# A change to a kernel

A Trainium2 kernel in Tile. Each change is traced through the code before it is run; then its result is given, and at the end why.

## The inputs

From the reference program:

~~~python
D_MODEL = 1024
BATCH = 1
SEQ = 256
DEPTH = 1
HEAD_DIM = 64
FOX_HEADS = 8
NSA_HEADS = 8
NSA_KV_HEADS = 2
CMP_BLOCK = 32
CMP_STRIDE = 16
CMP_HIDDEN = 256
SLC_BLOCK = 64
SLC_TOPK = 16
WINDOW = 512
Q_BLOCK = 128
N_GROUPS = 4
EXPERTS_PER_GROUP = 4
N_EXPERTS = N_GROUPS * EXPERTS_PER_GROUP
TOP_K_IN_GROUP = 2
D_EXPERT = 512
RMS_EPS = 1e-6
NEG_INF = -1e30
FORCE_SCORE = 1e4
FOX_W = FOX_HEADS * HEAD_DIM
NSA_W = NSA_HEADS * HEAD_DIM
NSA_KV_W = NSA_KV_HEADS * HEAD_DIM
IN_COLS = (FOX_W, FOX_W, FOX_W, FOX_HEADS,
           NSA_W, NSA_KV_W, NSA_KV_W, NSA_KV_W, NSA_KV_W, NSA_KV_W, NSA_KV_W, 3 * NSA_HEADS,
           D_MODEL, D_MODEL)
D_IN = sum(IN_COLS)
kernel_name = "hybrid_fox_nsa_hiermoe_block"
_drawn_inputs = setup_inputs
def setup_inputs(seed: int = 0) -> dict:
    key = jax.random.key(seed)
    ks = jax.random.split(key, 26)
    L = DEPTH
    def nrm(k, shape, scale):
        return jax.random.normal(k, shape, jnp.float32) * scale
    def gain(k, shape):
        return 1.0 + 0.02 * jax.random.normal(k, shape, jnp.float32)
    cmp_in = CMP_BLOCK * HEAD_DIM
    return {
        "x": nrm(ks[0], (BATCH, SEQ, D_MODEL), 1.0),
        "norm_mix_g": gain(ks[1], (L, D_MODEL)),
        "w_in": nrm(ks[2], (L, D_MODEL, D_IN), D_MODEL ** -0.5),
        "b_forget": jnp.linspace(1.0, 6.0, FOX_HEADS, dtype=jnp.float32)[None, :] + nrm(ks[3], (L, FOX_HEADS), 0.1),
        "fox_q_g": gain(ks[4], (L, HEAD_DIM)),
        "fox_k_g": gain(ks[5], (L, HEAD_DIM)),
        "nsa_q_g": gain(ks[6], (L, HEAD_DIM)),
        "nsa_k_g": gain(ks[7], (L, HEAD_DIM)),
        "cmp_k_w1": nrm(ks[8], (L, cmp_in, CMP_HIDDEN), cmp_in ** -0.5),
        "cmp_k_w2": nrm(ks[9], (L, CMP_HIDDEN, HEAD_DIM), CMP_HIDDEN ** -0.5),
        "cmp_k_pos": nrm(ks[10], (L, CMP_BLOCK, HEAD_DIM), 0.1),
        "cmp_v_w1": nrm(ks[11], (L, cmp_in, CMP_HIDDEN), cmp_in ** -0.5),
        "cmp_v_w2": nrm(ks[12], (L, CMP_HIDDEN, HEAD_DIM), CMP_HIDDEN ** -0.5),
        "cmp_v_pos": nrm(ks[13], (L, CMP_BLOCK, HEAD_DIM), 0.1),
        "w_fox_up": nrm(ks[14], (L, FOX_W, D_MODEL), FOX_W ** -0.5),
        "w_nsa_up": nrm(ks[15], (L, NSA_W, D_MODEL), NSA_W ** -0.5),
        "w_out": nrm(ks[16], (L, D_MODEL, D_MODEL), D_MODEL ** -0.5),
        "norm_ffn_g": gain(ks[17], (L, D_MODEL)),
        "w_group": nrm(ks[18], (L, D_MODEL, N_GROUPS), D_MODEL ** -0.5),
        "b_group": nrm(ks[19], (L, N_GROUPS), 0.01),
        "w_router": nrm(ks[20], (L, D_MODEL, N_EXPERTS), D_MODEL ** -0.5),
        "b_router": nrm(ks[21], (L, N_EXPERTS), 0.01),
        "w_gate": nrm(ks[22], (L, N_EXPERTS, D_MODEL, D_EXPERT), D_MODEL ** -0.5),
        "w_up": nrm(ks[23], (L, N_EXPERTS, D_MODEL, D_EXPERT), D_MODEL ** -0.5),
        "w_down": nrm(ks[24], (L, N_EXPERTS, D_EXPERT, D_MODEL), D_EXPERT ** -0.5),
    }
def setup_inputs(seed=0):
    import zlib
    import numpy as np
    out = dict(_drawn_inputs(seed))
    spreads = {}
    factors = {'norm_mix_g': 5.052,
     'fox_q_g': 8.0,
     'fox_k_g': 8.0,
     'nsa_q_g': 8.0,
     'nsa_k_g': 8.0,
     'cmp_k_pos': 5.161,
     'b_group': 46.36,
     'b_router': 55.927,
     'cmp_v_pos': 8.0,
     'norm_ffn_g': 8.0}
    for name, (base, spread) in spreads.items():
        noise = np.random.default_rng([zlib.crc32(name.encode()), seed]).standard_normal(out[name].shape)
        drawn = base * np.exp(spread * noise) if base else spread * noise
        out[name] = __import__('jax').numpy.asarray(drawn.astype(out[name].dtype))
    for name, factor in factors.items():
        out[name] = (out[name] * factor).astype(out[name].dtype)
    return out
~~~

## The kernel

This version passes the check below. Parts that the changes do not touch are left out, as marked.

~~~python
from contextlib import ExitStack
import concourse.bass as bass
import concourse.tile as tile
from concourse import mybir
from concourse.masks import make_identity
from concourse._compat import with_exitstack
F32 = mybir.dt.float32
F32R = mybir.dt.float32r
BF16 = mybir.dt.bfloat16
I32 = mybir.dt.int32
AF = mybir.ActivationFunctionType
ALU = mybir.AluOpType
# ... lines 13 to 16 left out
S = 256
D = 1024
# ... lines 19 to 23 left out
C_FQ, C_FK, C_FV, C_FF, C_NQ, C_KC, C_KW, C_GA, C_GB = 0, 512, 1024, 1536, 1544, 2056, 2568, 2848, 3872
@with_exitstack
def block_kernel(ctx, tc, a, out, dbg=None):
    nc = tc.nc
    V, A, G, T = nc.vector, nc.scalar, nc.gpsimd, nc.tensor
    stages = [ctx.enter_context(ExitStack()) for _ in range(7)]
    keep = ctx.enter_context(tc.tile_pool(name="keep", bufs=1))
    ps = ctx.enter_context(tc.tile_pool(name="ps", bufs=1, space=PSUM))
    names = {"o": ["o0"], "tp": ["tp0", "tp1"], "s": ["s0", "s1"], "z": ["z0", "z1", "z2"]}
    mws = [ctx.enter_context(tc.tile_pool(name="mw0", bufs=1, side="right"))]
# ... lines 34 to 40 left out
    wk = stages[1].enter_context(tc.tile_pool(name="wk", bufs=2, reuse_waits="tile"))
    def bank(shape, kind, dt=F32):
        tag = names[kind].pop(0)
        names[kind].append(tag)
# ... lines 45 to 54 left out
    g_mix, g_ffn = gT[:, 0:8], gT[:, 8:16]
# ... lines 56 to 60 left out
    def add_slots(pool, n):
        for _ in range(n):
            slots_.append((pool, f"m{len(slots_)}"))
    def load_expert(i):
        pr, m, c, e = i // 12, i // 4 % 3, i // 2 % 2, i % 2
        j, fine = i - sum(l < i for l in LATE), False
        if i in LATE:
            w = (wk, rt, lw)[LATE.index(i)].tile([128, 4, 512], F32, name="wl", tag=("gh", "yy", "wl")[LATE.index(i)])
        else:
# ... lines 70 to 72 left out
            if j < FINE:
                first.append(w)
        src = a[("w_gate", "w_up", "w_down")[m]][0, 2 * pr + e].rearrange("(k p) n -> p k n", p=128)
        src = src[:, c * 4:c * 4 + 4] if m < 2 else src[:, :, c * 512:c * 512 + 512]
        if i >= 90:
            rest.append((w, src))
# ... lines 79 to 87 left out
        tiles.setdefault((2 * pr + e, m), {})[c] = w
    def rsqrt(y, v, n, nm):
        u = at.tile([128, 32], F32, name="rs_u", bufs=2)
        P = v.shape[0]
        V.tensor_scalar(y.bitcast(I32), v.bitcast(I32), -0.5, float(0x5f3759df), op0=ALU.mult, op1=ALU.add)
        for _ in range(3):
            V.scalar_tensor_tensor(u[:P, :n], y, -0.5, y, op0=ALU.mult, op1=ALU.mult)
            V.tensor_tensor(u[:P, :n], u[:P, :n], v, op=ALU.mult)
            V.scalar_tensor_tensor(y, u[:P, :n], 1.5, y, op0=ALU.add, op1=ALU.mult)
    def rms_ops(r):
        v, y, u, v4, v16 = (r[:, i:i + 1] for i in range(5))
        nw = [lambda w=w: V.scalar_tensor_tensor(u, y, w, y, op0=ALU.mult, op1=ALU.mult) for w in (v, v4, v16)]
        ny = lambda: V.scalar_tensor_tensor(y, u, 3.0, y, op0=ALU.subtract, op1=ALU.mult)
# ... lines 101 to 103 left out
    def split(Ht, Lt, src, eng=None):
        A.activation(Ht, src, AF.Copy)
        (eng or V).tensor_tensor(Lt, src, Ht.bitcast(F32), op=ALU.subtract)
# ... lines 107 to 114 left out
    line = []
    done_ = {"load": 0, "hi": 0, "lo": 0, "half": 0}
    def next_of(what):
        i = done_[what]
        done_[what] += 1
        return line[i] if i < len(line) else None
    def load(n=1):
        for _ in range(n):
            P = next_of("load")
            if P:
                P["raw"] = raw_of()
                nc.sync.dma_start(out=P["raw"], in_=P["ap"])
    def hi():
        P = next_of("hi")
        if P:
            P["H"] = piece_of("wH")
            A.activation(P["H"], P["raw"], AF.Copy)
    def lo(eng=None):
        P = next_of("lo")
        if P:
            P["L"] = piece_of("wL")
            (eng or V).tensor_tensor(P["L"], P["raw"], P["H"].bitcast(F32), op=ALU.subtract)
    def go():
# ... lines 138 to 144 stand in the diff
            def f(t, P):
                if k0 == 0:
                    p.append(bank([128, 512], "z"))
                ts = slice(t * 128, t * 128 + 128)
                for k in (k0, k0 + 1):
                    T.matmul(p[t], hH[k // 4][:, k % 4, ts], P["H"][:, k - k0], start=(k == 0), stop=False)
                    T.matmul(p[t], hH[k // 4][:, k % 4, ts], P["L"][:, k - k0], start=False, stop=False)
                    T.matmul(p[t], hL[k // 4][:, k % 4, ts], P["H"][:, k - k0], start=False, stop=(k == 7))
# ... lines 153 to 155 left out
        for k0 in range(0, 8, 2):
            line.append({"ap": w_in[:, k0:k0 + 2, c0:c0 + 512], "mm": mm(k0)})
    def col_chunk(ap, K, rH, rL, done):
        p = []
        def mm(k0):
            def f(jj, P):
                if k0 == 0:
                    p.append(bank([128, 2, 256], "z"))
                for k in (k0, k0 + 1):
                    for j in (2 * jj, 2 * jj + 1):
                        o = p[jj][:, j % 2]
                        cs = slice(j * 128, j * 128 + 128)
                        T.matmul(o, P["H"][:, k - k0, cs], rH[k // 4][:, k % 4], start=(k == 0 and j % 2 == 0), stop=False, skip_group_check=True)
                        T.matmul(o, P["H"][:, k - k0, cs], rL[k // 4][:, k % 4], start=False, stop=False, skip_group_check=True)
                        T.matmul(o, P["L"][:, k - k0, cs], rH[k // 4][:, k % 4], start=False, stop=(k == K - 1), skip_group_check=True)
# ... lines 171 to 173 left out
        for k0 in range(0, K, 2):
            line.append({"ap": ap[:, k0:k0 + 2], "mm": mm(k0)})
    hH = [pool.tile([128, 4, S], F32R, name="hH", tag="hH") for pool in (act0, act)]
    hL = [pool.tile([128, 4, S], F32R, name="hL", tag="hL") for pool in (act0, act)]
# ... lines 178 to 188 left out
    with tc.manual_schedule():
# ... lines 190 to 192 left out
        WA = []
        for k in range(0, 8, 2):
            r = raw_of()
            Ht = piece_of("wH")
# ... lines 197 to 199 left out
            WA.append((Ht, r))
        rawB = []
        for i in range(2):
            r = spare[2 + i].rearrange("p a n -> p (a n)")[:, 0:1152].rearrange("p (k n) -> p k n", k=4)
            for c0, c1, c in ((C_KW, C_KW + 280, 0), (C_FF, C_FF + 8, 280)):
                nc.sync.dma_start(out=r[:, :, c:c + c1 - c0], in_=w_in[:, 4 * i:4 * i + 4, c0:c1])
            rawB.append(r)
        make_identity(nc, ident)
        G.iota(dist, pattern=[[-1, 256]], base=128, channel_multiplier=1, allow_small_or_imprecise_dtypes=True)
        dcmp = at.tile([128, 2, 16], F32, name="dcmp")
        G.iota(dcmp, pattern=[[128, 2], [-16, 16]], base=-31, channel_multiplier=1, allow_small_or_imprecise_dtypes=True)
        selv = at.tile([128, 8], F32, name="selv")
        for i in range(4):
            G.iota(selv[32 * i:32 * i + 32], pattern=[[-3, 8]], base=0, channel_multiplier=1, allow_small_or_imprecise_dtypes=True)
        hm = at.tile([128, 8], F32, name="hm")
        G.iota(hm, pattern=[[-16, 8]], base=0, channel_multiplier=1, allow_small_or_imprecise_dtypes=True)
        slot = keep.tile([128, CAP], F32, name="slot")
        G.iota(slot, pattern=[[1, CAP]], base=-1000, channel_multiplier=0, allow_small_or_imprecise_dtypes=True)
        pmc = at.tile([128, 128], F32, name="pmc")
        G.iota(pmc, pattern=[[1, 128]], base=0, channel_multiplier=-1, allow_small_or_imprecise_dtypes=True)
# ... lines 220 to 229 left out
        wr = keep.tile([128, 8, 20], F32, name="wr")
        nc.sync.dma_start(out=wr[:, :, 0:4], in_=a["w_group"][0].rearrange("(k p) n -> p k n", p=128))
        nc.sync.dma_start(out=wr[:, :, 4:20], in_=a["w_router"][0].rearrange("(k p) n -> p k n", p=128))
# ... lines 233 to 244 left out
        A.activation(gT, p[:, :16], AF.Copy)
# ... lines 246 to 251 left out
        def norm(src, k, ts):
            A.activation(hH[k // 4][:, k % 4, ts], src, AF.Copy, scale=g_mix[:, k:k + 1])
            V.scalar_tensor_tensor(hL[k // 4][:, k % 4, ts], src, g_mix[:, k:k + 1], hH[k // 4][:, k % 4, ts].bitcast(F32), op0=ALU.mult, op1=ALU.subtract)
        def mmA(k, t):
            (Ht, _), Lt = WA[k // 2], LA[k // 2]
            ts = slice(t * 128, t * 128 + 128)
            T.matmul(pA[t], hH[k // 4][:, k % 4, ts], Ht[:, k % 2], start=(k == 0), stop=False)
            T.matmul(pA[t], hH[k // 4][:, k % 4, ts], Lt[:, k % 2], start=False, stop=False)
            T.matmul(pA[t], hL[k // 4][:, k % 4, ts], Ht[:, k % 2], start=False, stop=(k == 7))
        LA = [piece_of("wL")]
        tl = [slice(t * 128, t * 128 + 128) for t in range(2)]
# ... lines 263 to 269 left out
        for k in range(2):
            norm(h1[k], k, tl[0])
            split(WA[0][0][:, k], LA[0][:, k], WA[0][1][:, k])
# ... lines 273 to 287 left out
        for k in range(2, 8, 2):
# ... lines 289 to 292 left out
            Ht, r = WA[k // 2]
# ... lines 294 to 320 left out
    V.tensor_scalar(cmask, dist, 0.0, BIG, op0=ALU.is_lt, op1=ALU.mult)
# ... lines 322 to 327 left out
    G.tensor_tensor(far, dist, cmask, op=ALU.add)
# ... lines 329 to 331 left out
    V.tensor_scalar(mcmp, dcmp, 0.0, BIG, op0=ALU.is_lt, op1=ALU.mult)
# ... lines 333 to 338 left out
    V.tensor_scalar(selt, selv, 2.5, None, op0=ALU.is_lt)
# ... lines 340 to 346 left out
    V.tensor_scalar(hmt, hm, 15.5, None, op0=ALU.is_lt)
    V.tensor_scalar(hm, hm, -0.5, None, op0=ALU.is_gt)
    V.tensor_tensor(hm, hm, hmt, op=ALU.mult)
    if FULL < CAP:
        V.memset(slot[:, FULL:], -1.0)
    before = keep.tile([128, 128], BF16, name="before")
    V.tensor_scalar(before, pmc, 0.0, None, op0=ALU.is_gt)
# ... lines 354 to 374 left out
    A.activation(rb, p, AF.Copy)
# ... lines 376 to 378 left out
    nqT = at.tile([128, 4, S], F32, name="nqT")
    fqT = at.tile([128, 4, S], F32, name="fqT", tag="e3")
    fkT = at.tile([128, 4, S], F32, name="fkT", tag="e2")
    v_f = at.tile([128, 2, 512], F32, name="v_f")
    tg = [late.tile([128, 8, S], F32, name=f"tg{i}") for i in range(2)]
    oA = [late.tile([128, 4, S], F32R, name=f"oA{i}") for i in range(2)]
    oB = [late.tile([128, 4, S], F32R, name=f"oB{i}") for i in range(2)]
    kSW = at.tile([128, 2, 2, 256], F32, name="kSW")
    order = [i for i in range(96) if i not in LATE]
    bg = []
    bg2 = []
    def spot(n=1):
        for _ in range(n):
            if bg or bg2:
                (bg or bg2).pop(0)()
    def qk_heads(qT, gain):
        st_ = {}
        def squares(t):
            st_["sq"] = wk.tile([128, 8, 64], F32, name="sqq", bufs=1)
# ... lines 398 to 400 left out
        def roots():
            ssf = st_["ss"].rearrange("p t h -> p (t h)")
            V.tensor_scalar(ssf, ssf, 1.0 / 64, EPS, op0=ALU.mult, op1=ALU.add)
            st_["rs"] = wk.tile([128, 2, 8], F32, name="qrs")
            rsqrt(st_["rs"].rearrange("p t h -> p (t h)"), ssf, 16, "q")
        def scaled(t):
            V.tensor_tensor(st_["raw"][t], st_["raw"][t], st_["rs"][:, t, :, None].to_broadcast([128, 8, 64]), op=ALU.mult)
        def turned(t):
# ... lines 409 to 411 left out
            A.activation(qT[:, :, t * 128:t * 128 + 128], p, AF.Copy, scale=gain)
        def done(t, p):
            if t == 0:
                st_["raw"] = [wk.tile([128, 8, 64], F32, name="qraw", bufs=2) for _ in range(2)]
                st_["ss"] = wk.tile([128, 16], F32, name="qss").rearrange("p (t h) -> p t h", t=2)
            A.activation(st_["raw"][t], p.rearrange("p (h d) -> p h d", h=8), AF.Copy, scale=rstd[:, t:t + 1])
            if t == 0:
                bg.append(lambda: squares(0))
            else:
                bg.extend([lambda: (sums(0), squares(1)), nothing, lambda: (sums(1), roots()), lambda: (scaled(0), scaled(1)), nothing,
                           lambda: turned(0), lambda: turned(1)])
        return done
    def nothing():
        pass
    def gate_done(i, hf):
        def done(jj, p):
            g_ = tg[i][:, 4 * hf + 2 * jj:4 * hf + 2 * jj + 2]
            V.tensor_tensor(g_, p, rb[:, None, :].to_broadcast([128, 2, S]), op=ALU.mult)
            bg.append(lambda: A.activation(g_, g_, AF.Tanh, scale=0.5))
        return done
    def fv_done(t, p):
        A.activation(v_f[:, t], p, AF.Copy, scale=rstd[:, t:t + 1])
    def gate_chunk(i, hf):
        c0 = (C_GA, C_GB)[i] + 512 * hf
        col_chunk(w_in[:, :, c0:c0 + 512], 8, hH, hL, gate_done(i, hf))
    def up_done(i, hf):
        def done(jj, p):
            c = slice(4 * hf + 2 * jj, 4 * hf + 2 * jj + 2)
            m = tg[i][:, c]
            V.scalar_tensor_tensor(m, m, 1.0, p, op0=ALU.add, op1=ALU.mult)
            if i == 0:
                V.tensor_tensor(m, m, tg[1][:, c], op=ALU.add)
                split(mixH[hf][:, 2 * jj:2 * jj + 2], mixL[hf][:, 2 * jj:2 * jj + 2], m)
        return done
    def nsa_unit(pr, b):
        g, vb = pr // 2, (v_s, v_w)[b]
        def scores(ps_):
            for t, c in ((0, slice(0, 128)), (1, slice(128, 384))):
                for i in (1, 0):
                    r = slice(64 * i, 64 * i + 64)
                    T.matmul(ps_[i][:, c], nqT[r, pr, t * 128:t * 128 + 128], kSW[r, b, g, 0:128 * (t + 1)], start=True, stop=True)
        return dict(scores=scores, more=[[alibi[:, 2 * pr + i, 128:256], alibi[:, 2 * pr + i]] for i in range(2)],
                    gate=ng[:, :, 2 * pr:2 * pr + 2, 1 + b].rearrange("p t h -> p h t"),
                    vs=[[vb[:, k, g * 64:g * 64 + 64] for k in range(2)]] * 2, first=b == 0, cmp=pr if b else None, out=oB if b else None, pr=pr)
    def fox_unit(pr):
        def scores(ps_):
            for t, c in ((0, slice(0, 128)), (1, slice(128, 384))):
                n, ts = 128 * (t + 1), slice(t * 128, t * 128 + 128)
                rs_ = [(i, slice(64 * i, 64 * i + 64), 2 * pr + i) for i in (1, 0)]
                for i, r, h in rs_:
                    T.matmul(ps_[i][:, c], sel[r, 0, h:h + 1].to_broadcast([64, 128]), pbf[r, 0:n], start=True, stop=False)
                    T.matmul(ps_[i][:, c], pbf[r, ts], sel[r, 1, h:h + 1].to_broadcast([64, n]), start=False, stop=False)
                for i, r, h in rs_:
                    T.matmul(ps_[i][:, c], fqT[r, pr, ts], fkT[r, pr, 0:n], start=False, stop=True)
        return dict(scores=scores, more=[[cmask[:, 128:256], cmask]] * 2, gate=None,
                    vs=[[v_f[:, k, (2 * pr + i) * 64:(2 * pr + i) * 64 + 64] for k in range(2)] for i in range(2)], first=True, cmp=None, out=oA, pr=pr)
    cols = (slice(0, 128), slice(128, 384))
    obank = [None]
    def u_scores(u):
        ps_ = [bank([128, 512], "s") for i in range(2)]
        u["scores"](ps_)
        u["mx"] = wk.tile([128, 2, 2], F32, name="mx", bufs=4)
        u["sm"] = wk.tile([128, 2, 2], F32, name="sm", bufs=4)
        u["sc"] = [wk.tile([128, 384], F32, name="sc", bufs=4) for i in range(2)]
# ... lines 476 to 483 left out
    def u_norm(u):
        V.reciprocal(u["sm"], u["sm"])
        if u["gate"] is not None:
# ... lines 487 to 491 left out
    def u_turn(u):
        u["PT"] = []
        for i in range(2):
            p = bank([128, 384], "tp")
            for j in range(3):
                T.transpose(p[:, 128 * j:128 * j + 128], u["sc"][i][:, 128 * j:128 * j + 128], ident)
            PT = wk.tile([128, 384], F32, name="PT", bufs=4)
            A.activation(PT, p, AF.Copy)
            u["PT"].append(PT)
    def u_av(u):
# ... lines 502 to 518 stand in the diff
    row_chunk(C_FK, qk_heads(fkT, gk_fox))
    row_chunk(C_FV, fv_done)
    gate_chunk(0, 1)
    gate_chunk(1, 0)
    gate_chunk(1, 1)
    for i, nm, oX in ((1, "w_nsa_up", oB), (0, "w_fox_up", oA)):
# ... lines 525 to 530 stand in the diff
        w1t[j] = []
        for kv in range(2):
            r = spare[(4, 1)[j // 2 % 2]][:, kv].rearrange("p (h j f) -> p h j f", h=2, j=2)
            for hf in range(2):
                nc.sync.dma_start(out=r[:, hf], in_=w1[kv][:, j:j + 2, hf])
            w1t[j].append(r)
    with tc.manual_schedule():
        load(2)
        load_w1(0)
        load(2)
        load_w1(2)
        pB = [bank([128, 512], "z") for t in range(2)]
        WB = []
        def splitB(i):
            Ht, Lt = piece_of("wH"), piece_of("wL")
# ... lines 546 to 554 stand in the diff
                    T.matmul(pB[t][:, :288], hL[k // 4][:, k % 4, ts], Hk, start=False, stop=(k == 7))
        cT = spare[2][:, 0].rearrange("p (a k) -> p a k", a=4)
        blkT = spare[3][:, 0].rearrange("p (v j g n) -> p v j g n", v=2, j=16, g=2)
        kdup = spare[2][:, 1].rearrange("p (a e d) -> p a e d", a=8, e=2)
        krf = kraw.rearrange("p b t g d -> p (b t g) d")
        kssf = kss.rearrange("p b t g -> p (b t g)")
        krs = at.tile([128, 8], F32, name="krs")
        sqk = wk.tile([128, 8, 64], F32, name="sqq", bufs=1)
# ... lines 563 to 568 left out
        def blocks(kv):
            for e in range(2):
                r = slice(64 * e, 64 * e + 64)
# ... lines 572 to 574 left out
                V.tensor_tensor(dst, src, posT[r, kv][:, None, None, :].to_broadcast([64, 2, 15, 16]), op=ALU.add)
# ... lines 576 to 589 left out
        hi()
        mmB(2)
        for i in range(2):
            A.activation(cT[:, 2 * i:2 * i + 2], pc[i], AF.Copy)
        hi()
        lo()
        V.memset(blkT[:, :, :, :, 15:16], 0.0)
        mmB(3)
        hi()
        blocks(0)
        lo()
        for t in range(2):
            p, rs1 = pB[t], rstd[:, t:t + 1]
            A.activation(kraw[:, 1, t], p[:, 0:128].rearrange("p (g d) -> p g d", g=2), AF.Copy, scale=rs1)
            A.activation(v_w[:, t], p[:, 128:256], AF.Copy, scale=rs1)
            A.activation(ngate[:, t], p[:, 256:280], AF.Exp, scale=nrstd[:, t:t + 1])
            V.scalar_tensor_tensor(ffr[:, t], p[:, 280:288], rs1, bfo, op0=ALU.mult, op1=ALU.add)
        fe = wk.tile([128, 16], F32, name="fe", bufs=1)
        gjunk = wk.tile([128, 1], F32, name="gjunk", bufs=1)
        fu = wk.tile([128, 16], F32, name="fu", bufs=1)
# ... lines 610 to 612 left out
        def kk_turn(b):
# ... lines 614 to 617 left out
            A.activation(kSW[:, b], p.rearrange("p g t k -> p g (t k)"), AF.Copy, scale=gk_nsa)
        def half_a(*fs):
            go()
            lo()
            load()
            for f in fs:
                f()
        def half_b(*fs):
            go()
            hi()
            for f in fs:
                f()
        def k_sums():
            V.tensor_reduce(kssf, sqk, axis=AX.X, op=ALU.add)
            V.tensor_scalar(kssf, kssf, 1.0 / 64, EPS, op0=ALU.mult, op1=ALU.add)
        def k_scaled():
            for i in range(2):
                V.tensor_tensor(kdup[:, :, i], krf, krs[:, :, None].to_broadcast([128, 8, 64]), op=ALU.mult)
        def f_table():
            V.tensor_scalar(fu, fe, 1.0, None, op0=ALU.add)
            A.activation(fl, fu, AF.Ln)
            A.activation(gjunk, fl[:, 0:1], AF.Exp)
        def gates_():
            V.tensor_scalar(ngate, ngate, 1.0, None, op0=ALU.add)
# ... lines 642 to 649 stand in the diff
        load_w1(6)
        half_a(k_scaled)
        half_b(gates_)
        kk_turn(0)
        half_a(spot)
        kk_turn(1)
        half_b(spot)
        mlp(4)
        half_a(spot, spot)
        mlp(6)
        hb = wk.tile([64, 256], F32, name="hb", tag="PT", bufs=4)
        A.activation(hb, ph[64:128, 0:256], AF.Copy)
        hs = wk.tile([64, 256], F32, name="hs", tag="PT", bufs=4)
        ge = wk.tile([64, 256], F32, name="ge", tag="PT", bufs=4)
# ... lines 664 to 670 left out
        half_a(spot)
        half_b(spot, spot, lambda: V.scalar_tensor_tensor(ge, ge, 1.0, hs, op0=ALU.add, op1=ALU.mult))
        hT = wk.tile([128, 2, 64], F32, name="hT", bufs=1)
        hTv = at.tile([128, 2, 2, 4, 16], F32, name="hTv")
        pw = {}
        def g_turn():
# ... lines 677 to 680 left out
            V.tensor_copy(hTv, hT[:, :, 32:64].rearrange("p f (g n) -> p f g n", g=2)[:, :, :, None, :].to_broadcast([128, 2, 2, 4, 16]))
        def c_in():
# ... lines 683 to 689 left out
        kcst = wk.tile([32, 2], F32, name="kcst", bufs=1)
        kcn = wk.tile([32, 2, 64], F32, name="kcn", bufs=1)
        kcT = at.tile([128, 32], F32, name="kcT")
        scT = wk.tile([128, 2, 256], F32, name="sqq", bufs=1)
        s_c = at.tile([128, 2, 8, 16], F32, name="s_c", tag="hTv")
        scf = s_c.rearrange("p t h n -> p (t h) n")
        mc = wk.tile([128, 16], F32, name="mc", bufs=1)
        pcT = at.tile([128, S], F32, name="pcT", tag="dist")
        cum = wk.tile([128, 2, 8], F32, name="cum", bufs=1)
        cpart = at.tile([128, 2, 2, 64], BF16, name="cpart")
        pbf = at.tile([128, S], BF16, name="pbf")
        ks_ = wk.tile([32, 64], F32, name="kcs", bufs=1)
        def c_root():
            V.tensor_scalar(kcst[:, 0:1], kcst[:, 0:1], 1.0 / 64, EPS, op0=ALU.mult, op1=ALU.add)
            rsqrt(kcst[:, 1:2], kcst[:, 0:1], 1, "kc")
            V.tensor_scalar(kcn, pw[0][0:32, None, 0:64].to_broadcast([32, 2, 64]), kcst[:, 1:2], None, op0=ALU.mult)
            V.tensor_tensor(vblk, pw[0][:, None, 64:128].to_broadcast([128, 8, 64]), hm[:, :, None].to_broadcast([128, 8, 64]), op=ALU.mult)
        def c_turn():
# ... lines 708 to 710 left out
        def c_scores():
            p = bank([128, 2, 256], "tp")
            for qd in range(2):
                for i in (1, 0, 3, 2):
                    h = 4 * qd + i
                    r = slice(64 * (h % 2), 64 * (h % 2) + 64)
                    T.matmul(p[32 * i:32 * i + 32, qd], kcT[r], nqT[r, h // 2], start=True, stop=True, tile_position=(64 * (h % 2), 32 * i))
            A.activation(scT, p, AF.Copy)
        def c_bias():
# ... lines 720 to 725 left out
        def c_exp():
            V.tensor_reduce(mc, scf, axis=AX.X, op=ALU.min)
            V.tensor_tensor(scf, scf, mc[:, :, None].to_broadcast([128, 16, 16]), op=ALU.subtract)
            A.activation(scf, scf, AF.Exp, scale=-1.0)
        def c_norm():
# ... lines 731 to 734 left out
            V.tensor_tensor(mct, mct, anyv[:, :, None].to_broadcast([128, 2, 8]), op=ALU.mult)
            V.tensor_tensor(scf, scf, mc[:, :, None].to_broadcast([128, 16, 16]), op=ALU.mult)
        def c_out():
# ... lines 738 to 741 left out
        def f_log():
            V.scalar_tensor_tensor(fu, fu, -1.0, fe, op0=ALU.add, op1=ALU.subtract)
            V.tensor_tensor(fu, fl, fu, op=ALU.subtract)
            V.scalar_tensor_tensor(fl, ff2, 0.0, fu, op0=ALU.min, op1=ALU.subtract)
        def f_sum():
# ... lines 747 to 752 left out
            for i in range(3):
                dk = cpart[:, :, 0, i:24:3]
                V.tensor_copy(dk, cum)
                V.tensor_scalar(cpart[:, :, 0, 32 + i:56:3], dk, -1.0, None, op0=ALU.mult)
                if i < 2:
                    V.tensor_tensor(cum, cum, dk, op=ALU.subtract)
            V.tensor_copy(cpart[:, :, 1], cpart[:, :, 0])
        def f_turn():
            pb = bank([128, 2, 128], "tp", BF16)
# ... lines 762 to 768 stand in the diff
        units = [nsa_unit(pr, b) for pr in range(4) for b in range(2)] + [fox_unit(pr) for pr in range(4)]
# ... lines 770 to 777 stand in the diff
            if u:
                u_exps(u)
            spot()
            lo()
# ... lines 782 to 795 stand in the diff
            if 3 <= n < 3 + NS[0]:
                load_expert(order[EARLY])
                EARLY += 1
            go()
            spot()
            hi()
        assert len(bg) < 3 and not bg2, (len(bg), len(bg2))
        stages[1].close()
        mws.append(ctx.enter_context(tc.tile_pool(name="mw1", bufs=1, side="right", reuse_waits="tile")))
        add_slots(mws[1], NS[1])
        mixH = [pool.tile([128, 4, S], F32R, name="mixH", tag="hH") for pool in (act0, act)]
        mixL = [pool.tile([128, 4, S], F32R, name="mixL", tag="hL") for pool in (act0, act)]
        for i in range(8):
            go()
            lo()
            load()
            spot()
            go()
            hi()
            spot()
# ... lines 816 to 822 stand in the diff
    A.activation(root, root, AF.Sqrt)
    stages[2].close()
# ... lines 825 to 831 stand in the diff
    xTt = rt.tile([128, 2, 8, 128], F32, name="xT", tag="yy")
    xT = [xTt[:, t] for t in range(2)]
    xH = [rt.tile([128, D], F32R, name="xH0")]
    xL = [rt.tile([128, D], F32R, name="xL0")]
    ssq = small_([128, 2, 4], "ssq")
    rs = small_([128, 2, 8], "rs")
# ... lines 838 to 845 left out
    def onehot(d, t, e0, n):
        V.tensor_tensor(d[:, t].rearrange("p (e c) -> p e c", e=n), slot[:, None, :].to_broadcast([128, n, CAP]),
                        rank[t][:, e0:e0 + n, None].to_broadcast([128, n, CAP]), op=ALU.is_equal)
    def route_ops(t):
        l5, b = lg[:, t].rearrange("p (g e) -> p g e", e=4), beat[:, t]
        bf = b.rearrange("p g i j -> p g (i j)")
        def block(i, j, op):
            S2 = [128, 5, 2, 2]
            return lambda: V.tensor_tensor(b[:, :, i:i + 2, j:j + 2], l5[:, :, None, j:j + 2].to_broadcast(S2),
                                           l5[:, :, i:i + 2, None].to_broadcast(S2), op=op)
# ... lines 856 to 858 left out
        return [lambda: V.scalar_tensor_tensor(lg[:, t], ros[t][:, 0:20], rs[:, t, 1:2], brt, op0=ALU.mult, op1=ALU.add),
# ... lines 860 to 862 left out
                lambda: V.scalar_tensor_tensor(Cm[:, t], cnt[:, t, 4:20].rearrange("p (g e) -> p g e", e=4), 1.5,
                                               ohg[:, t, :, None].to_broadcast([128, 4, 4]), op0=ALU.is_lt, op1=ALU.mult)]
    def flip4(t, c):
        p = bank([128, 4, 128], "tp")
        for j in range(4):
            T.transpose(p[:, j], xm[t][:, (4 * c + j) * 128:(4 * c + j) * 128 + 128], ident)
        return p
    def flip2(i):
        p = bank([128, 2, 128], "tp")
        for j in range(2):
            T.transpose(p[:, j], xm[1][:, (2 * i + j) * 128:(2 * i + j) * 128 + 128], ident)
        A.activation(xT[1][:, 2 * i:2 * i + 2], p, AF.Copy)
    def logits(t, k0, k1):
        for k in range(k0, k1):
            T.matmul(ros[t][:, 0:20], xT[t][:, k], wr[:, k], start=(k == 0), stop=(k == 7))
    def square(t, c0, c1, i):
        A.activation(junk[:, c0 % 512:c0 % 512 + c1 - c0], xm[t][:, c0:c1], AF.Square, accum_out=ssq[:, t, i:i + 1])
    py = [bank([128, 512], "s") for t in range(2)]
    pz = [bank([128, 512], "z") for i in range(3)]
    def zpart(t, c0, c1):
        return pz[0][:, c0:c1] if t == 0 else pz[1 + c0 // 256][:, c0 % 256:c0 % 256 + c1 - c0]
# ... lines 884 to 890 stand in the diff
        mws.append(ctx.enter_context(tc.tile_pool(name=f"mw{i}", bufs=1, side="right", reuse_waits="tile")))
        add_slots(mws[i], NS[i])
    def piece(i, c):
        r = raw_of()
        nc.sync.dma_start(out=r, in_=wo[:, 2 * i:2 * i + 2, 512 * c:512 * c + 512])
# ... lines 896 to 916 stand in the diff
        for t in range(2):
            mm(i, 0, t)
    for t in range(2):
        evac(t, 0, 512)
    for i in (2, 3):
        piece(i, 1)
# ... lines 923 to 928 left out
    lw_ = ctx.enter_context(ExitStack())
    lw = lw_.enter_context(tc.tile_pool(name="lw", bufs=1, side="right", reuse_waits="tile"))
    p = flip4(0, 0)
    A.activation(xT[0][:, 0:4], p, AF.Copy)
    p = flip4(1, 0)
    A.activation(xT[1][:, 0:4], p, AF.Copy)
# ... lines 935 to 941 stand in the diff
    evac(0, 512, 1024)
    square(0, 512, 1024, 1)
    for t in range(2):
        V.tensor_scalar(rs[:, t, 5:6], ssq[:, t, 0:1], 1.0 / D, EPS, op0=ALU.mult, op1=ALU.add)
    mm(2, 1, 1, 0, 256)
    mm(3, 1, 1, 0, 256)
    p = flip4(0, 1)
    mm(2, 1, 1, 256, 512)
    A.activation(xT[0][:, 4:8], p, AF.Copy)
    logits(0, 4, 8)
    mm(3, 1, 1, 256, 512)
    evac(1, 512, 768)
# ... lines 954 to 960 stand in the diff
    load_expert(LATE[2])
    with tc.manual_schedule():
        def root_ops(t, i):
            v, y, u, q = (rs[:, t, j:j + 1] for j in range(4))
            return [lambda: A.activation(q, ssq[:, t, i:i + 1], AF.Sqrt, scale=1.0 / D, bias=rs[:, t, 5:6]),
                    lambda: V.reciprocal(y, q),
                    lambda: V.scalar_tensor_tensor(u, y, v, y, op0=ALU.mult, op1=ALU.mult),
                    lambda: V.scalar_tensor_tensor(y, u, 3.0, y, op0=ALU.subtract, op1=ALU.mult)]
# ... lines 969 to 989 left out
        act = ctx.enter_context(tc.tile_pool(name="act2", bufs=1, reuse_waits="tile"))
        wk = ctx.enter_context(tc.tile_pool(name="wk2", bufs=1, reuse_waits="tile"))
        for i in LATE[:2]:
            load_expert(i)
        slots_.append((keep, "x"))
# ... lines 995 to 1002 stand in the diff
        keep_warm(8)
        Sr = wk.tile([128, 2, 4 * CAP], F32R, name="one4")
# ... lines 1005 to 1010 stand in the diff
        def gmm(i, t):
            ks = parts[i][0]
            for j, k in enumerate(ks):
                cs = slice(k * 128, k * 128 + 128)
                T.matmul(gp[i][:, j], xH[t][:, cs], Sr[:, t], start=(t == 0 and j == 0), stop=False, skip_group_check=True)
                T.matmul(gp[i][:, j], xL[t][:, cs], Sr[:, t], start=False, stop=(t == 1), skip_group_check=True)
# ... lines 1017 to 1030 left out
        for i, (ks, _) in enumerate(parts):
            gmm(i, 1)
            for j, k in enumerate(ks):
                if i % 2 == 0:
                    V.tensor_scalar(xg[:, k], gp[i][:, j], g_ffn[:, k:k + 1], None, op0=ALU.mult)
                else:
                    A.activation(xg[:, k], gp[i][:, j], AF.Copy, scale=g_ffn[:, k:k + 1])
# ... lines 1038 to 1050 left out
    V.tensor_reduce(gm, gl, axis=AX.X, op=ALU.max)
# ... lines 1052 to 1055 left out
    V.tensor_reduce(most, pc_, axis=AX.X, op=ALU.max)
# ... lines 1057 to 1059 left out
    V.tensor_tensor(ge_, gl, gm[:, :, None].to_broadcast(B4), op=ALU.subtract)
    A.activation(ge_, ge_, AF.Exp)
    esel = small_(B5, "esel")
    V.tensor_tensor(esel, el, ohg[:, :, :, None].to_broadcast(B5), op=ALU.mult)
# ... lines 1064 to 1066 left out
    V.tensor_reduce(em, ein, axis=AX.X, op=ALU.max)
    V.tensor_tensor(ein, ein, em[:, :, None].to_broadcast(B4), op=ALU.subtract)
# ... lines 1069 to 1073 left out
    V.tensor_tensor(cw5, Cm, ein[:, :, None, :].to_broadcast(B5), op=ALU.mult)
# ... lines 1075 to 1077 left out
    V.tensor_reduce(gs, ge_, axis=AX.X, op=ALU.add)
    V.tensor_tensor(ws, ws, gs, op=ALU.mult)
    V.reciprocal(ws, ws)
    V.tensor_tensor(cw[:, :, 0:16], cw[:, :, 0:16], ws[:, :, None].to_broadcast([128, 2, 16]), op=ALU.mult)
# ... lines 1082 to 1085 left out
    for i in range(3):
        V.tensor_copy(cb3[:, :, :, i], cres)
        if i < 2:
            V.tensor_tensor(cres, cres, cb3[:, :, :, i], op=ALU.subtract)
    nxt = [sum(NS) + 1]
    acc = [bank([128, 512], nm) for nm in ("o", "s", "s", "z")]
    names["z"].pop()
    acc = [acc[0:2], acc[2:4]]
    def gather(q):
        xg = wk.tile([128, 8, 256], F32, name="xg")
        Sr = (wk, wk1[0])[q % 2].tile([128, 2, 4 * CAP], F32R, name="one4")
        for t in range(2):
            onehot(Sr, t, 4 * q, 4)
        for k in range(0, 8, 2):
            p = bank([128, 2, 256], "tp")
            for j in range(2):
                cs = slice((k + j) * 128, (k + j) * 128 + 128)
                for i, (X, t) in enumerate(((xH, 0), (xL, 0), (xH, 1), (xL, 1))):
                    T.matmul(p[:, j], X[t][:, cs], Sr[:, t], start=(i == 0), stop=(i == 3))
            V.tensor_tensor(xg[:, k:k + 2], p, g_ffn[:, k:k + 2, None].to_broadcast([128, 2, 256]), op=ALU.mult)
        return xg
    def slots(pr):
        Sb = wk.tile([128, 2, 2 * CAP], BF16, name="one2")
        for t in range(2):
            onehot(Sb, t, 2 * pr, 2)
        p = bank([128, 9], "tp")
        for i, cc in enumerate((2 * pr, 2 * pr + 1, 16)):
            for t in range(2):
                T.matmul(p[:, 3 * i:3 * i + 3], Sb[:, t], cb3[:, t, cc], start=(t == 0), stop=(t == 1))
        c = wk.tile([128, 3], F32, name="csl")
        j6 = wk.tile([128, 6], F32, name="j6")
# ... lines 1117 to 1137 left out
    def scatter(yHL, ST, c0, n, first=False, stop=False):
# ... lines 1139 to 1148 left out
    def down(pr, f, p, c0, n=512, both=(0, 1)):
# ... lines 1150 to 1152 left out
    def expert_pair(pr, pend):
# ... lines 1154 to 1157 left out
        A.activation(sg, pg, AF.Silu, scale=c[:, 1:2])
# ... lines 1159 to 1162 left out
        for c0 in (0, 512) if pend else ():
# ... lines 1164 to 1176 left out
        for c0 in (0, 512):
# ... lines 1178 to 1185 left out
        if pr == 0:
            lw_.close()
            wk1.append(ctx.enter_context(tc.tile_pool(name="wk3", bufs=1, side="right", reuse_waits="tile")))
# ... lines 1189 to 1195 left out
        A.activation(sg, pg, AF.Silu, scale=c[:, 1:2])
# ... lines 1197 to 1218 left out
        def leave(t, c0, n, more=None, eng=None):
# ... lines 1220 to 1254 left out
    for pr in range(7):
# ... lines 1256 to 1326 left out
~~~

## The check

Each version is built for the chip and then run in the instruction-level simulator with its race detector on. The run must end, and the outputs must be finite and agree with the reference within bounds. A version can fail by a data race, a semaphore race, a deadlock, NaN or inf, wrong values, a read of memory that it has not written, or a refusal by the build. The simulator fills memory that was never written with NaN and refuses most reads of bytes that still belong to an earlier tile. Tile gives a tile its slot at its first write; tiles of one tag take their slots in the order in which the code first writes them, while other ready work may be reordered; a deadlock over slots is found when the kernel is built.

## Change 1, to the kernel above

~~~diff
--- before.py
+++ after.py
@@ -138,7 +138,8 @@
         i = done_["half"]
         done_["half"] += 1
         if i < 2 * len(line):
-            line[i // 2]["mm"](i % 2, line[i // 2])
+            P = line[i // 2]
+            P["mm"](i % 2, P)
     def row_chunk(c0, done):
         p = []
         def mm(k0):
@@ -502,17 +503,22 @@
         if u["first"]:
             obank[0] = bank([128, 256], "o")
         o, last = obank[0], u["out"] is not None
+        u["o"] = o
         for k, c, cs in ((0, slice(0, 256), slice(0, 256)), (1, slice(256, 384), slice(128, 256))):
             for i in (1, 0):
                 T.matmul(o[64 * i:64 * i + 64, cs], u["vs"][i][k], u["PT"][i][:, c], start=(u["first"] and k == 0),
                          stop=(last and k == 1 and u["cmp"] is None), tile_position=(0, 64 * i), skip_group_check=True)
+    def u_out(u):
+        if u["out"] is None:
+            return
+        o = u["o"]
         if u["cmp"] is not None:
             T.matmul(o, vblk[:, 2 * u["pr"]:2 * u["pr"] + 2].rearrange("p a d -> p (a d)"), pcT, start=False, stop=True, skip_group_check=True)
-    def u_out(u):
+        u["ob"] = wk.tile([128, S], F32, name="ob")
+        A.activation(u["ob"], o, AF.Copy)
+    def u_parts(u):
         if u["out"] is not None:
-            ob = wk.tile([128, S], F32, name="ob")
-            A.activation(ob, obank[0], AF.Copy)
-            split(u["out"][0][:, u["pr"]], u["out"][1][:, u["pr"]], ob)
+            split(u["out"][0][:, u["pr"]], u["out"][1][:, u["pr"]], u["ob"])
     row_chunk(C_NQ, qk_heads(nqT, gq_nsa))
     row_chunk(C_FQ, qk_heads(fqT, gq_fox))
     gate_chunk(0, 0)
@@ -525,6 +531,11 @@
         for hf in range(2):
             wu = a[nm][0].rearrange("(k p) n -> p k n", p=128)
             col_chunk(wu[:, :, 512 * hf:512 * hf + 512], 4, oX[0:1], oX[1:2], up_done(i, hf))
+    wo = a["w_out"][0].rearrange("(k p) n -> p k n", p=128)
+    WO = {}
+    for i, c in ((0, 0), (1, 0), (0, 1), (1, 1)):
+        WO[i, c] = {"ap": wo[:, 2 * i:2 * i + 2, 512 * c:512 * c + 512]}
+        line.append(WO[i, c])
     w1 = [a[nm][0].rearrange("(h j p) f -> p j h f", p=128, h=2) for nm in ("cmp_k_w1", "cmp_v_w1")]
     w1t = {}
     def load_w1(j):
@@ -546,9 +557,9 @@
             split(Ht[:, :, :288], Lt[:, :, :288], rawB[i // 2][:, i % 2 * 2:i % 2 * 2 + 2])
             WB.append((Ht, Lt))
         def mmB(i):
-            for k in (2 * i, 2 * i + 1):
-                Hk, Lk = (w[:, k % 2, :288] for w in WB[i])
-                for t in range(2):
+            for t in range(2):
+                for k in (2 * i, 2 * i + 1):
+                    Hk, Lk = (w[:, k % 2, :288] for w in WB[i])
                     ts = slice(t * 128, t * 128 + 128)
                     T.matmul(pB[t][:, :288], hH[k // 4][:, k % 4, ts], Hk, start=(k == 0), stop=False)
                     T.matmul(pB[t][:, :288], hH[k // 4][:, k % 4, ts], Lk, start=False, stop=False)
@@ -642,8 +653,8 @@
             V.reciprocal(ngate, ngate)
         half_a(lambda: blocks(1))
         half_b(lambda: A.activation(sqk, krf, AF.Square), lambda: A.activation(fe, fe, AF.Exp))
+        half_a(k_sums)
         mlp(0)
-        half_a(k_sums)
         half_b(lambda: rsqrt(krs, kssf, 8, "k"), f_table)
         mlp(2)
         load_w1(4)
@@ -762,7 +773,7 @@
             for t in range(2):
                 T.transpose(pb[:, t], cpart[:, t].rearrange("p a c -> p (a c)"), identb)
             V.tensor_copy(pbf, pb.rearrange("p t k -> p (t k)"))
-        bg[:] = [g_turn, c_in, c_root, c_turn, c_scores, c_bias, c_exp, c_norm, c_out] + bg
+        bg[:] = [g_turn, c_in, c_root, nothing, c_turn, c_scores, c_bias, c_exp, c_norm, nothing, c_out] + bg
         bg2.extend([f_log, f_sum, nothing, f_turn])
         EARLY = 0
         add_slots(mws[0], NS[0])
@@ -770,8 +781,11 @@
         for n in range(len(units) + 1):
             u = units[n] if n < len(units) else None
             v = units[n - 1] if n else None
+            w = units[n - 2] if n > 1 else None
             if v:
                 u_turn(v)
+            if w and w["cmp"] is not None:
+                u_out(w)
             if u:
                 u_scores(u)
             go()
@@ -782,14 +796,19 @@
             load()
             go()
             spot()
+            if w and w["cmp"] is not None:
+                u_parts(w)
             hi()
             if v:
                 u_av(v)
             go()
             if u:
                 u_norm(u)
-            if v:
+            if v and v["cmp"] is None:
                 u_out(v)
+                u_parts(v)
+            if n > 2 and bg2:
+                bg2.pop(0)()
             spot()
             lo()
             load()
@@ -816,7 +835,7 @@
             if i < NS[1]:
                 load_expert(order[EARLY])
                 EARLY += 1
-        G.tensor_tensor(wr, wr, g_ffn[:, :, None].to_broadcast([128, 8, 20]), op=ALU.mult)
+        V.tensor_tensor(wr, wr, g_ffn[:, :, None].to_broadcast([128, 8, 20]), op=ALU.mult)
         G.tensor_scalar(wr, wr, -0.5, None, op0=ALU.mult)
     root = late.tile([128, 1], F32, name="root")
     A.activation(root, tg[1][:, 7, 0:1], AF.Square)
@@ -825,7 +844,6 @@
     mws.append(ctx.enter_context(tc.tile_pool(name="mw2", bufs=1, side="right", reuse_waits="tile")))
     add_slots(mws[2], NS[2])
     rt = ctx.enter_context(tc.tile_pool(name="rt", bufs=1, side="right", reuse_waits="tile"))
-    wo = a["w_out"][0].rearrange("(k p) n -> p k n", p=128)
     xm = x_sb
     def small_(shape, nm, dt=F32):
         return rt.tile(shape, dt, name=nm)
@@ -884,7 +902,6 @@
     def evac(t, c0, c1):
         src = zpart(t, c0 - 512, c1 - 512) if c0 >= 512 else py[t]
         V.scalar_tensor_tensor(xm[t][:, c0:c1], src, 0.5, x_sb[t][:, c0:c1], op0=ALU.mult, op1=ALU.add)
-    WO = {}
     def more_slots(i, *ended):
         for j in ended:
             stages[j].close()
@@ -896,21 +913,22 @@
         Ht = piece_of("wH")
         Lt = piece_of("wL")
         split(Ht, Lt, r)
-        WO[i, c] = Ht, Lt
+        WO[i, c] = {"H": Ht, "L": Lt}
     def mm(i, c, t, c0=0, c1=512):
         if c and t == 1 and c1 - c0 > 256:
             return mm(i, c, t, 0, 256), mm(i, c, t, 256, 512)
         for k in (2 * i, 2 * i + 1):
-            Hk, Lk = (w[:, k % 2, c0:c1] for w in WO[i, c])
+            Hk, Lk = (WO[i, c][w][:, k % 2, c0:c1] for w in "HL")
             ts = slice(t * 128, t * 128 + 128)
             o = zpart(t, c0, c1) if c else py[t]
             T.matmul(o, mixH[k // 4][:, k % 4, ts], Hk, start=(k == 0), stop=False, skip_group_check=True)
             T.matmul(o, mixH[k // 4][:, k % 4, ts], Lk, start=False, stop=False, skip_group_check=True)
             T.matmul(o, mixL[k // 4][:, k % 4, ts], Hk, start=False, stop=(k == 7), skip_group_check=True)
     for i, c in ((0, 0), (1, 0), (0, 1), (1, 1)):
-        piece(i, c)
         for t in range(2):
             mm(i, c, t)
+        lo()
+        hi()
     more_slots(3, 6)
     for i in (2, 3):
         piece(i, 0)
@@ -935,7 +953,7 @@
     for t in range(2):
         square(t, 0, 512, 0)
     A.activation(xH[0][:, 0:512], xm[0][:, 0:512], AF.Copy)
-    G.tensor_tensor(xL[0][:, 0:512], xm[0][:, 0:512], xH[0][:, 0:512].bitcast(F32), op=ALU.subtract)
+    V.tensor_tensor(xL[0][:, 0:512], xm[0][:, 0:512], xH[0][:, 0:512].bitcast(F32), op=ALU.subtract)
     mm(2, 1, 0)
     mm(3, 1, 0)
     logits(0, 0, 4)
@@ -954,7 +972,7 @@
     square(1, 512, 768, 1)
     flip2(2)
     A.activation(xH[0][:, 512:], xm[0][:, 512:], AF.Copy)
-    G.tensor_tensor(xL[0][:, 512:], xm[0][:, 512:], xH[0][:, 512:].bitcast(F32), op=ALU.subtract)
+    V.tensor_tensor(xL[0][:, 512:], xm[0][:, 512:], xH[0][:, 512:].bitcast(F32), op=ALU.subtract)
     V.scalar_tensor_tensor(rs[:, 0, 0:1], ssq[:, 0, 1:2], 1.0 / D, rs[:, 0, 5:6], op0=ALU.mult, op1=ALU.add)
     for i in range(EARLY, sum(NS)):
         load_expert(order[i])
@@ -995,8 +1013,6 @@
         xH.append(act.tile([128, D], F32R, name="xH1"))
         xL.append(act.tile([128, D], F32R, name="xL1"))
         A.activation(xH[1], xm[1], AF.Copy)
-        for c in (slice(0, 512), slice(512, 1024)):
-            G.tensor_tensor(xL[1][:, c], xm[1][:, c], xH[1][:, c].bitcast(F32), op=ALU.subtract)
         load_expert(order[sum(NS)])
         logits(1, 6, 8)
         T.matmul(ros[0][:, 20:36], before, Cb[:, 0], start=True, stop=True)
@@ -1005,6 +1021,8 @@
         r1[0]()
         onehot(Sr, 0, 0, 4)
         run(*r1[1:])
+        for c in (slice(0, 512), slice(512, 1024)):
+            V.tensor_tensor(xL[1][:, c], xm[1][:, c], xH[1][:, c].bitcast(F32), op=ALU.subtract)
         xg = wk.tile([128, 8, 256], F32, name="xg")
         parts = [((0,), "s"), ((1,), "tp"), ((2, 3), "tp"), ((4, 5), "z"), ((6, 7), "z")]
         gp = [bank([128, len(ks), 256], nm) for ks, nm in parts]
~~~

### Trace

**Step 1: the hunks, in order.**
- `go`: names `P`; same call.
- `u_av`/`u_out`/`u_parts`: the `o` bank is stored per unit; the `cmp` matmul moves into `u_out`; the split moves into `u_parts`; `ob` tag in `wk`.
- `wo`, `WO`: four entries without `"mm"` are appended to `line`.
- `mmB`: loops over `t` and `k` swapped, banks `pB[0..1]`.
- `half_a(k_sums)` moves ahead of `mlp(0)`.
- `bg`: two `nothing` entries added.
- Unit loop: `u_out`/`u_parts` of `units[n-2]` for units with `cmp`; an extra `bg2.pop(0)()`.
- `wr` product goes from GpSimd to Vector.
- `wo`, `WO` old definitions removed; `WO[i, c]` becomes a dict; the first four `piece` calls become `lo()`, `hi()` after each pair of `mm`.
- `xL[0]` halves move to Vector; `xL[1]` moves to Vector and behind `run(*r1[1:])`.

**Step 2: can `go()` reach an entry without `"mm"`?**
Row chunks: NQ, FQ, FK, FV, four entries each, 16. Gate chunks: 4 × 4 = 16. Up chunks: 4 × 2 = 8. That is 40 entries with `mm`, 80 halves; `WO` holds indices 40 to 43.

Calls of `go`: printed before the unit loop are `half_a` ×6 and `half_b` ×5. The alternation lacks one `half_b` between `half_a(spot, spot)` and `half_a(spot)`, where lines 664 to 670 are left out; all 80 halves had to run before, and 12 + 13×4 + 8×2 = 80 agrees with one there. The guard `i < 2 * len(line)` now admits 88, but call 80 uses index 79, `line[39]`. No call lands on `line[40]`.

**Step 3: are H and L of every `WO` entry written before `mm` reads them?**
Loads: 2 + 2 + 6 + 26 + 8 = 44, so `line[40..43]` all get `"raw"`. Printed `hi`: 3 + 6 + 26 + 8 = 43, so H exists for 40, 41, 42. Printed `lo`: 2 + 6 + 26 + 8 = 42, so L exists for 40, 41. Some lines before `mmB(2)` are left out; more calls there would only put the counters further on.

First trip, (0,0) = 40: both present; then `lo()` makes L of 42 and `hi()` makes H of 43. Second, (1,0) = 41: present; `lo()` makes L of 43 and `hi()` returns `None`. Third, 42, and last, 43: present. The append order equals the loop order. The entries use keys `"H"` and `"L"`, as `piece` now stores and `for w in "HL"` reads.

**Step 4: do the `wH`, `wL` or raw rings fill up?**
At the end of each half pair, H is three entries ahead of what has been consumed, and this lead holds through the final eight trips: 43 against 40. After `mm(0,0)`, `hi()` restores three, never more. `load` stays four ahead and follows `lo` as before. The raw and piece tiles were also taken after `stages[2].close()` by the former code, through `piece`, and still are for (2,0) onward, so their pools outlive the four entries. No slot waits on a later reader.

**Step 5: the one `o` bank.**
`names["o"]` has one tag. Units alternate `(pr,0)` (`first=True`, `out=None`) and `(pr,1)` (`first=False`, `cmp=pr`), then four fox units.

n=1: `u_av(units[0])` takes the bank. n=2: `u_av(units[1])` adds to it. n=3: `u_turn(units[2])`, then `u_out(units[1])` issues the last matmul and the ScalarE copy to `ob`; only afterwards does `u_av(units[2])` take a new tile. The TensorE order is transposes, `cmp` matmul, scores, later `u_av`; the copy stands on ScalarE behind the PT copies alone. No circle.

n=9: `w = units[7]` is emptied first; `units[8]`, fox, then takes the bank and leaves in the same trip through `v["cmp"] is None`. n=12: `units[11]` leaves; `units[10]` has `cmp` None and left at n=11. Each unit with `out` leaves exactly once. The `cmp` matmul keeps `start=False` and still adds to bits set by `u_av`, with no other start in that bank between; the Trainium skill's PSUM page makes the clearing per bank and quadrant, and the intervening matmuls write other banks.

**Step 6: is `pcT` written before `u_out` reads it?**
There are four `spot` calls per trip. `c_out` is item 11, so it runs at the third spot of n=2. The first `u_out` with `cmp` stands in n=3. `vblk` is written by `c_root`, item 3. Both precede.

**Step 7: do the two extra `nothing`s make the `qraw` ring (two slots) deadlock?**
FQ's `done` comes at halves 14 and 15, in n=0. Its eight background items follow `c_out`: `squares(0)` at spot 12, `scaled` at 16, `nothing` at 17, `turned(0)` at 18, `turned(1)` at 19. FK's `done(0)` comes at half 30, call 31, loop call 19: third `go` of n=4. Spot 18 is the second of n=4, ahead of it. FK's `done(1)` is the fourth `go` of n=4; spot 19 precedes that `go`. Both slots have their last reader emitted first, by the narrowest margin.

`sqq`, one slot: `scT` is written at item 6 and `squares(0)` at 12. `c_bias` stands between, though its body is left out; the relative order within `bg` is unchanged.

**Step 8: are `fqT`, `fkT`, `pbf` ready for n=8?**
`fqT` is complete at spot 19. Two tanh items from gate (0,0), appended in n=2, take spots 20 and 21; FK then runs 22 to 29, with `turned(1)` at the first spot of n=7. `bg2` runs by the new line: `f_log` n=3, `f_sum` n=4, `nothing` n=5, `f_turn` n=6. `fox_unit` scores first at n=8. The final gate appends its two tanh items in n=12 and each is popped by the next `spot`, so the assert holds.

**Step 9: `mmB` and `k_sums`.**
Each `pB[t]` still runs k ascending from `start=(k == 0)` to `stop=(k == 7)`, in separate banks. `k_sums` reads `sqk`, written in the preceding `half_b`; `blocks(1)` still precedes `mlp(0)`.

**Step 10: engine changes.**
All moved subtractions read SBUF tiles starting at partition 0, so the Vector hang over differing quadrants has no ground. `wr` on Vector followed by GpSimd `tensor_scalar` is a tracked dependency. `xL[1]` is written behind `run(*r1[1:])` and ahead of the `xg` tile and `gmm`, whose `t=1` calls read it; its input `xH[1]` is emitted earlier on ScalarE.

**Step 11: weighing.**
No fault was found. The riskiest new access is FK's ScalarE write into the `qraw` slots; `turned(0)` and `turned(1)` at spots 18 and 19 close it. Next come the `WO` pieces, closed by the `lo()`/`hi()` pairs in the loop. The remaining doubt is in unprinted lines. The forecast is a pass.

Verdict before the run: it passes the check (chance of passing: 88 in 100).

### Result

The version passed the check.

## Why change 1 passed

A near version read memory that it had not written, or went out of bounds:

~~~text
RuntimeError: Attempt to read data for sbuf tensor pbf_798 (id: 145) accessed memory that's uninitialized
~~~

From that version to this one:

~~~diff
--- before.py
+++ after.py
@@ -515,7 +515,9 @@
         if u["cmp"] is not None:
             T.matmul(o, vblk[:, 2 * u["pr"]:2 * u["pr"] + 2].rearrange("p a d -> p (a d)"), pcT, start=False, stop=True, skip_group_check=True)
-        ob = wk.tile([128, S], F32, name="ob")
-        A.activation(ob, o, AF.Copy)
-        split(u["out"][0][:, u["pr"]], u["out"][1][:, u["pr"]], ob)
+        u["ob"] = wk.tile([128, S], F32, name="ob")
+        A.activation(u["ob"], o, AF.Copy)
+    def u_parts(u):
+        if u["out"] is not None:
+            split(u["out"][0][:, u["pr"]], u["out"][1][:, u["pr"]], u["ob"])
     row_chunk(C_NQ, qk_heads(nqT, gq_nsa))
     row_chunk(C_FQ, qk_heads(fqT, gq_fox))
@@ -783,4 +785,6 @@
             if v:
                 u_turn(v)
+            if w and w["cmp"] is not None:
+                u_out(w)
             if u:
                 u_scores(u)
@@ -791,8 +795,8 @@
             lo()
             load()
-            if w and w["cmp"] is not None:
-                u_out(w)
             go()
             spot()
+            if w and w["cmp"] is not None:
+                u_parts(w)
             hi()
             if v:
@@ -803,4 +807,7 @@
             if v and v["cmp"] is None:
                 u_out(v)
+                u_parts(v)
+            if n > 2 and bg2:
+                bg2.pop(0)()
             spot()
             lo()
~~~

The place closest to breaking is `pbf`. `f_turn` writes it with `V.tensor_copy(pbf, ...)`, and the fox units' `scores` read it as `pbf[r, 0:n]`, first for `units[8]` at n=8. `f_turn` is the fourth entry of `bg2`, and `spot` takes from `bg2` only when `bg` is empty.

`bg` starts with 11 entries, two of them the added `nothing`. FQ's eight, two tanh entries and FK's eight follow, which makes 29. Four spots per trip put entry 29 at the first spot of n=7, if the left-out lines leave `bg` empty beforehand. Spots 30 to 32 then run `f_log`, `f_sum` and `nothing`. `f_turn` falls to spot 33, in n=8 but behind `u_scores(u)`.

The near version lacks `if n > 2 and bg2: bg2.pop(0)()`, and its message names `pbf` as uninitialized; the reader is likely this first fox matmul. With the line, the four entries run at n=3, 4, 5 and 6, so the write is issued two trips before the read. The rule comes from the message and the code: dependencies follow the order in which the code issues, so a read issued ahead of its only write has nothing to wait for.

On a chip. No chip run of this version is shown, and a pass in the simulator leaves that open.

The trace in hindsight. The forecast was right. Step 8 decided it: it names the new pop and places `f_turn` at n=6 against the read at n=8. It did not count that spots alone would reach `f_turn` only at spot 33, and step 11 ranked the `qraw` slots as riskiest instead.

Step 3 is false in "Printed `hi`: 3 + 6 + 26 + 8 = 43": five `half_b` calls are printed, so the printed sum is 42; the sixth is inferred from left-out lines. The other sums recount correctly.

Steps 2, 3, 4, 7 and 8 rest on that unprinted `half_b`, and the spot numbers from 12 on in steps 7 and 8 on `bg` being empty at `bg[:] =`, which puts its own 11 entries in front of whatever is left. The pass settles that `qraw` and the piece rings do not deadlock under Tile and that every `WO` entry is ready.

To carry over. When entries are added to a deferred-work queue that gates a second queue, count the slot at which the last entry of the second queue is issued and compare it with the first read of what that entry writes.
